# GLA intra-chunk level scores: alternating PSUM banks between consecutive levels and relaxing the PE wait on the DVE

A Trainium2 kernel in raw Bass, reviewed for correctness before it was run.

## The reference

~~~python
import math
import jax, jax.numpy as jnp
from jax import lax
import numpy as np
D_MODEL = 1024
BATCH = 1
SEQ = 1024
DEPTH = 2
DEC_BATCH = 8
DEC_SEQ = 8
PAST_LEN = 2048
PAGE_SIZE = 128
F32 = jnp.float32
N_EVEN = (DEPTH + 1) // 2
N_ODD = DEPTH // 2
GLA_HEADS = 4
GLA_DK = 64
GLA_DV = 128
GLA_GATE_RANK = 16
GLA_TAU = 16.0
GLA_CHUNK = 16
DSA_HEADS = 8
DSA_KV_HEADS = 2
DSA_GROUP = DSA_HEADS // DSA_KV_HEADS
HEAD_DIM = 64
IDX_HEADS = 8
IDX_DIM = 64
DSA_TOPK = 256
DSA_QBLOCK = 128
SWA_HEADS = 16
SWA_KV_HEADS = 4
SWA_GROUP = SWA_HEADS // SWA_KV_HEADS
WINDOW = 128
ROPE_THETA = 150000.0
D_FF = -(-8 * D_MODEL // (3 * 256)) * 256
ALPHA = (2.0 * DEPTH) ** 0.25
BETA = (8.0 * DEPTH) ** -0.25
LN_EPS = 1e-5
RMS_EPS = 1e-6
EVEN_COLS = (GLA_HEADS * GLA_DK, GLA_HEADS * GLA_DK, GLA_HEADS * GLA_DV, GLA_HEADS * GLA_DV, GLA_GATE_RANK,
             DSA_HEADS * HEAD_DIM, DSA_KV_HEADS * HEAD_DIM, DSA_KV_HEADS * HEAD_DIM,
             IDX_HEADS * IDX_DIM, IDX_DIM, IDX_HEADS)
EVEN_MIX = GLA_HEADS * GLA_DV + DSA_HEADS * HEAD_DIM
ODD_COLS = (SWA_HEADS * HEAD_DIM, SWA_KV_HEADS * HEAD_DIM, SWA_KV_HEADS * HEAD_DIM)
ODD_MIX = SWA_HEADS * HEAD_DIM
kernel_name = "hybrid_gla_dsa_swa_deepnorm_step"
def split_cols(h, sizes):
    return jnp.split(h, np.cumsum(sizes)[:-1].tolist(), axis=-1)
def layer_norm(x, g, b):
    xf = x.astype(F32)
    mu = xf.mean(-1, keepdims=True)
    var = jnp.square(xf - mu).mean(-1, keepdims=True)
    return ((xf - mu) * lax.rsqrt(var + LN_EPS) * g + b).astype(x.dtype)
def swiglu(x, w_gu, w_down):
    gate, up = jnp.split(x @ w_gu, 2, axis=-1)
    return (jax.nn.silu(gate) * up) @ w_down
def rope(x, pos):
    half = HEAD_DIM // 2
    inv = ROPE_THETA ** (-jnp.arange(half, dtype=F32) / half)
    ang = pos.astype(F32)[:, None] * inv[None, :]
    cos = jnp.cos(ang)[None, :, None, :]
    sin = jnp.sin(ang)[None, :, None, :]
    x1 = x[..., :half].astype(F32)
    x2 = x[..., half:].astype(F32)
    return jnp.concatenate([x1 * cos - x2 * sin, x2 * cos + x1 * sin], axis=-1).astype(x.dtype)
def gla_chunked(q, k, v, glog, s0):
    B, L, H, DK = q.shape
    DV = v.shape[-1]
    C = math.gcd(L, GLA_CHUNK)
    n = L // C
    q, k, v, glog = [t.reshape(B, n, C, H, t.shape[-1]) for t in (q, k, v, glog)]
    b = jnp.cumsum(glog.astype(F32), axis=2)
    causal = jnp.tril(jnp.ones((C, C), bool))[None, None, :, :, None, None]
    diff = b[:, :, :, None] - b[:, :, None, :]
    decay = jnp.exp(jnp.where(causal, diff, -jnp.inf))
    a = jnp.einsum('bnthd,bnshd,bntshd->bnhts', q, k, decay)
    o_intra = jnp.einsum('bnhts,bnshv->bnthv', a, v)
    q_in = q * jnp.exp(b)
    b_last = b[:, :, -1]
    k_in = k * jnp.exp(b_last[:, :, None] - b)
    kv = jnp.einsum('bnshd,bnshv->bnhdv', k_in, v)
    def step(S, inp):
        qi, dec, kvi = inp
        o = jnp.einsum('bthd,bhdv->bthv', qi, S)
        S = jnp.exp(dec)[..., None] * S + kvi
        return S, o
    S, o_inter = lax.scan(step, s0.astype(F32),
                          (jnp.moveaxis(q_in, 1, 0), jnp.moveaxis(b_last, 1, 0), jnp.moveaxis(kv, 1, 0)))
    o = o_intra + jnp.moveaxis(o_inter, 0, 1)
    return o.reshape(B, L, H, DV), S
def gla_out(o, r, norm_g):
    B, L = o.shape[:2]
    of = o.astype(F32)
    of = of * lax.rsqrt(jnp.mean(of * of, -1, keepdims=True) + RMS_EPS) * norm_g
    return (of.reshape(B, L, -1) * jax.nn.silu(r.astype(F32))).astype(r.dtype)
def indexer_scores(iq, iw, ik):
    dots = jax.nn.relu(jnp.einsum('bqhd,bsd->bqhs', iq, ik).astype(F32))
    return jnp.einsum('bqhs,bqh->bqs', dots, iw.astype(F32))
def dsa_attend(q, k_sel, v_sel, valid):
    B, Q = q.shape[:2]
    qg = q.reshape(B, Q, DSA_KV_HEADS, DSA_GROUP, HEAD_DIM)
    s = jnp.einsum('bqkgd,bqnkd->bqkgn', qg, k_sel).astype(F32) * HEAD_DIM ** -0.5
    s = jnp.where(valid[:, :, None, None, :], s, -jnp.inf)
    p = jax.nn.softmax(s, axis=-1)
    o = jnp.einsum('bqkgn,bqnkd->bqkgd', p.astype(v_sel.dtype), v_sel)
    return o.reshape(B, Q, DSA_HEADS * HEAD_DIM)
def dsa_prompt(q, k, v, iq, ik, iw):
    B, L = q.shape[:2]
    kk = min(DSA_TOPK, L // 4)
    nb = L // DSA_QBLOCK
    blk = lambda t: jnp.moveaxis(t.reshape(B, nb, DSA_QBLOCK, *t.shape[2:]), 1, 0)
    key_pos = jnp.arange(L)
    def one_block(args):
        i, qb, iqb, iwb = args
        t = i * DSA_QBLOCK + jnp.arange(DSA_QBLOCK)
        sc = indexer_scores(iqb, iwb, ik)
        sc = jnp.where((key_pos[None, :] <= t[:, None])[None], sc, -jnp.inf)
        _, idx = lax.top_k(sc, kk)
        ks = jax.vmap(lambda a, j: a[j])(k, idx)
        vs = jax.vmap(lambda a, j: a[j])(v, idx)
        return dsa_attend(qb, ks, vs, idx <= t[None, :, None])
    o = lax.map(one_block, (jnp.arange(nb), blk(q), blk(iq), blk(iw)))
    return jnp.moveaxis(o, 0, 1).reshape(B, L, -1)
def dsa_sample(layer, q, k_new, v_new, iq, ik_new, iw, cache_k, cache_v, cache_idx, page_table):
    Bd, Q = q.shape[:2]
    L = PAST_LEN + Q
    kk = min(DSA_TOPK, L // 4)
    ik_past = cache_idx[layer, page_table].reshape(Bd, PAST_LEN, IDX_DIM)
    ik_all = jnp.concatenate([ik_past, ik_new], axis=1)
    t = PAST_LEN + jnp.arange(Q)
    sc = indexer_scores(iq, iw, ik_all)
    sc = jnp.where((jnp.arange(L)[None, :] <= t[:, None])[None], sc, -jnp.inf)
    _, idx = lax.top_k(sc, kk)
    bidx = jnp.arange(Bd)[:, None, None]
    in_past = (idx < PAST_LEN)[..., None, None]
    ip = jnp.minimum(idx, PAST_LEN - 1)
    phys = page_table[bidx, ip // PAGE_SIZE]
    off = ip % PAGE_SIZE
    inew = jnp.clip(idx - PAST_LEN, 0, Q - 1)
    ks = jnp.where(in_past, cache_k[layer, phys, off], k_new[bidx, inew])
    vs = jnp.where(in_past, cache_v[layer, phys, off], v_new[bidx, inew])
    return dsa_attend(q, ks, vs, idx <= t[None, :, None])
def even_project(x, w_in, gate_w2, gate_b):
    B, L, _ = x.shape
    gq, gk, gv, gr, gg, dq, dk, dv, iq, ik, iw = split_cols(x @ w_in, EVEN_COLS)
    glog = jax.nn.log_sigmoid((gg @ gate_w2 + gate_b).astype(F32)) / GLA_TAU
    gla = (gq.reshape(B, L, GLA_HEADS, GLA_DK) * GLA_DK ** -0.5,
           gk.reshape(B, L, GLA_HEADS, GLA_DK),
           gv.reshape(B, L, GLA_HEADS, GLA_DV),
           gr,
           glog.reshape(B, L, GLA_HEADS, GLA_DK))
    dsa = (dq.reshape(B, L, DSA_HEADS, HEAD_DIM),
           dk.reshape(B, L, DSA_KV_HEADS, HEAD_DIM),
           dv.reshape(B, L, DSA_KV_HEADS, HEAD_DIM),
           iq.reshape(B, L, IDX_HEADS, IDX_DIM),
           ik,
           iw * (IDX_HEADS ** -0.5 * IDX_DIM ** -0.5))
    return gla, dsa
def even_prompt(x, w_in, gate_w2, gate_b, norm_g, w_out):
    (gq, gk, gv, gr, glog), (dq, dk, dv, iq, ik, iw) = even_project(x, w_in, gate_w2, gate_b)
    s0 = jnp.zeros((x.shape[0], GLA_HEADS, GLA_DK, GLA_DV), F32)
    o_gla, S = gla_chunked(gq, gk, gv, glog, s0)
    y_gla = gla_out(o_gla, gr, norm_g)
    y_dsa = dsa_prompt(dq, dk, dv, iq, ik, iw)
    out = jnp.concatenate([y_gla, y_dsa.astype(y_gla.dtype)], axis=-1) @ w_out
    return out, (dk, dv, ik, S)
def even_sample(layer, x, cache_k, cache_v, cache_idx, state_gla, page_table, w_in, gate_w2, gate_b, norm_g, w_out):
    (gq, gk, gv, gr, glog), (dq, dk, dv, iq, ik, iw) = even_project(x, w_in, gate_w2, gate_b)
    o_gla, S = gla_chunked(gq, gk, gv, glog, state_gla[layer])
    y_gla = gla_out(o_gla, gr, norm_g)
    y_dsa = dsa_sample(layer, dq, dk, dv, iq, ik, iw, cache_k, cache_v, cache_idx, page_table)
    out = jnp.concatenate([y_gla, y_dsa.astype(y_gla.dtype)], axis=-1) @ w_out
    return out, (dk, dv, ik, S)
def sink_attend(q, k, v, mask, sinks):
    s = jnp.einsum('bnqkgd,bnckd->bnkgqc', q, k).astype(F32) * HEAD_DIM ** -0.5
    s = jnp.where(mask[None, :, None, None], s, -jnp.inf)
    sink = sinks.astype(F32).reshape(1, 1, SWA_KV_HEADS, SWA_GROUP, 1, 1)
    m = jnp.maximum(s.max(-1, keepdims=True), sink)
    p = jnp.exp(s - m)
    p = p / (p.sum(-1, keepdims=True) + jnp.exp(sink - m))
    return jnp.einsum('bnkgqc,bnckd->bnqkgd', p.astype(v.dtype), v)
def swa_qkv(x, w_in, pos):
    B, L, _ = x.shape
    qh, kh, vh = split_cols(x @ w_in, ODD_COLS)
    q = rope(qh.reshape(B, L, SWA_HEADS, HEAD_DIM), pos)
    k = rope(kh.reshape(B, L, SWA_KV_HEADS, HEAD_DIM), pos)
    v = vh.reshape(B, L, SWA_KV_HEADS, HEAD_DIM)
    return q, k, v
def odd_prompt(x, w_in, sinks, w_out):
    B, L, _ = x.shape
    q, k, v = swa_qkv(x, w_in, jnp.arange(L))
    nb = L // WINDOW
    qb = q.reshape(B, nb, WINDOW, SWA_KV_HEADS, SWA_GROUP, HEAD_DIM)
    kb = k.reshape(B, nb, WINDOW, SWA_KV_HEADS, HEAD_DIM)
    vb = v.reshape(B, nb, WINDOW, SWA_KV_HEADS, HEAD_DIM)
    band = lambda t: jnp.concatenate([jnp.concatenate([jnp.zeros_like(t[:, :1]), t[:, :-1]], axis=1), t], axis=2)
    a = jnp.arange(WINDOW)[None, :, None]
    c = jnp.arange(2 * WINDOW)[None, None, :]
    blk = jnp.arange(nb)[:, None, None]
    mask = (c > a) & (c <= a + WINDOW) & ((blk > 0) | (c >= WINDOW))
    o = sink_attend(qb, band(kb), band(vb), mask, sinks).reshape(B, L, ODD_MIX)
    return o @ w_out, (k[:, -WINDOW:], v[:, -WINDOW:])
def odd_sample(x, buf_k, buf_v, w_in, sinks, w_out):
    Bd, Q, _ = x.shape
    pos = PAST_LEN + jnp.arange(Q)
    q, k, v = swa_qkv(x, w_in, pos)
    kc = jnp.concatenate([buf_k, k], axis=1)
    vc = jnp.concatenate([buf_v, v], axis=1)
    kpos = PAST_LEN - WINDOW + jnp.arange(WINDOW + Q)
    d = pos[:, None] - kpos[None, :]
    mask = ((d >= 0) & (d < WINDOW))[None]
    o = sink_attend(q.reshape(Bd, 1, Q, SWA_KV_HEADS, SWA_GROUP, HEAD_DIM), kc[:, None], vc[:, None], mask, sinks)
    return o.reshape(Bd, Q, ODD_MIX) @ w_out, (kc[:, -WINDOW:], vc[:, -WINDOW:])
def trunk(x, even_fn, odd_fn, ffn_w_gu, ffn_w_down, ln_g, ln_b):
    even_states, odd_states = [], []
    for l in range(DEPTH):
        if l % 2 == 0:
            mix, st = even_fn(l // 2, x)
            even_states.append(st)
        else:
            mix, st = odd_fn(l // 2, x)
            odd_states.append(st)
        h = layer_norm(ALPHA * x + mix, ln_g[l, 0], ln_b[l, 0])
        x = layer_norm(ALPHA * h + swiglu(h, ffn_w_gu[l], ffn_w_down[l]), ln_g[l, 1], ln_b[l, 1])
    ev = [jnp.stack(z) for z in zip(*even_states)]
    od = [jnp.stack(z) for z in zip(*odd_states)]
    return x, ev, od
def setup_inputs(seed: int = 0) -> dict:
    key = jax.random.key(seed)
    ks = iter(jax.random.split(key, 32))
    nrm = lambda shape, scale: jax.random.normal(next(ks), shape, F32) * scale
    n_pages = PAST_LEN // PAGE_SIZE
    n_used = DEC_BATCH * n_pages
    n_pool = n_used + (n_used + 3) // 4
    perm = jax.random.permutation(next(ks), n_pool)
    page_table = perm[:n_used].reshape(DEC_BATCH, n_pages).astype(jnp.int32)
    return {
        "x_prompt": nrm((BATCH, SEQ, D_MODEL), 1.0),
        "x_sample": nrm((DEC_BATCH, DEC_SEQ, D_MODEL), 1.0),
        "cache_k": nrm((N_EVEN, n_pool, PAGE_SIZE, DSA_KV_HEADS, HEAD_DIM), 1.0),
        "cache_v": nrm((N_EVEN, n_pool, PAGE_SIZE, DSA_KV_HEADS, HEAD_DIM), 1.0),
        "cache_idx": nrm((N_EVEN, n_pool, PAGE_SIZE, IDX_DIM), 1.0),
        "state_gla": nrm((N_EVEN, DEC_BATCH, GLA_HEADS, GLA_DK, GLA_DV), 1.0),
        "state_swa_k": nrm((N_ODD, DEC_BATCH, WINDOW, SWA_KV_HEADS, HEAD_DIM), 1.0),
        "state_swa_v": nrm((N_ODD, DEC_BATCH, WINDOW, SWA_KV_HEADS, HEAD_DIM), 1.0),
        "page_table": page_table,
        "w_in_even": nrm((N_EVEN, D_MODEL, sum(EVEN_COLS)), D_MODEL ** -0.5),
        "gla_gate_w2": nrm((N_EVEN, GLA_GATE_RANK, GLA_HEADS * GLA_DK), GLA_GATE_RANK ** -0.5),
        "gla_gate_b": nrm((N_EVEN, GLA_HEADS * GLA_DK), 0.1),
        "gla_norm_g": 1.0 + nrm((N_EVEN, GLA_DV), 0.02),
        "w_out_even": nrm((N_EVEN, EVEN_MIX, D_MODEL), EVEN_MIX ** -0.5 * BETA),
        "w_in_odd": nrm((N_ODD, D_MODEL, sum(ODD_COLS)), D_MODEL ** -0.5),
        "swa_sinks": nrm((N_ODD, SWA_HEADS), 1.0),
        "w_out_odd": nrm((N_ODD, ODD_MIX, D_MODEL), ODD_MIX ** -0.5 * BETA),
        "ffn_w_gu": nrm((DEPTH, D_MODEL, 2 * D_FF), D_MODEL ** -0.5),
        "ffn_w_down": nrm((DEPTH, D_FF, D_MODEL), D_FF ** -0.5 * BETA),
        "ln_g": 1.0 + nrm((DEPTH, 2, D_MODEL), 0.02),
        "ln_b": nrm((DEPTH, 2, D_MODEL), 0.02),
    }
def reference(x_prompt, x_sample, cache_k, cache_v, cache_idx, state_gla, state_swa_k, state_swa_v, page_table,
              w_in_even, gla_gate_w2, gla_gate_b, gla_norm_g, w_out_even, w_in_odd, swa_sinks, w_out_odd,
              ffn_w_gu, ffn_w_down, ln_g, ln_b):
    even_p = lambda i, h: even_prompt(h, w_in_even[i], gla_gate_w2[i], gla_gate_b[i], gla_norm_g[i], w_out_even[i])
    odd_p = lambda i, h: odd_prompt(h, w_in_odd[i], swa_sinks[i], w_out_odd[i])
    even_s = lambda i, h: even_sample(i, h, cache_k, cache_v, cache_idx, state_gla, page_table, w_in_even[i],
                                      gla_gate_w2[i], gla_gate_b[i], gla_norm_g[i], w_out_even[i])
    odd_s = lambda i, h: odd_sample(h, state_swa_k[i], state_swa_v[i], w_in_odd[i], swa_sinks[i], w_out_odd[i])
    y_prompt, (k_p, v_p, idx_p, gla_p), (swk_p, swv_p) = trunk(x_prompt, even_p, odd_p, ffn_w_gu, ffn_w_down, ln_g, ln_b)
    y_sample, (k_s, v_s, idx_s, gla_s), (swk_s, swv_s) = trunk(x_sample, even_s, odd_s, ffn_w_gu, ffn_w_down, ln_g, ln_b)
    return (y_prompt, y_sample, k_p, v_p, idx_p, gla_p, swk_p, swv_p, k_s, v_s, idx_s, gla_s, swk_s, swv_s)
_drawn_inputs = setup_inputs
def setup_inputs(seed=0):
    import zlib
    import numpy as np
    out = dict(_drawn_inputs(seed))
    spreads = {}
    factors = {'gla_norm_g': 31.054,
     'swa_sinks': 8.0,
     'cache_k': 4.07,
     'cache_v': 3.288,
     'cache_idx': 3.466}
    for name, (base, spread) in spreads.items():
        noise = np.random.default_rng([zlib.crc32(name.encode()), seed]).standard_normal(out[name].shape)
        drawn = base * np.exp(spread * noise) if base else spread * noise
        out[name] = __import__('jax').numpy.asarray(drawn.astype(out[name].dtype))
    for name, factor in factors.items():
        out[name] = (out[name] * factor).astype(out[name].dtype)
    return out
~~~

## The kernel before

This version passed the check below.

Parts that the change does not touch are left out, as marked.

~~~python
from contextlib import ExitStack
import math
import concourse.bass as bass
from concourse import mybir
ALU = mybir.AluOpType
ACT = mybir.ActivationFunctionType
AX_X = mybir.AxisListType.X
F32 = mybir.dt.float32
F32R = mybir.dt.float32r
BF16 = mybir.dt.bfloat16
I32 = mybir.dt.int32
U8 = mybir.dt.uint8
P = 128
D = 1024
KD = D // P
SEQ, DEC_BATCH, DEC_SEQ = 1024, 8, 8
NS = DEC_BATCH * DEC_SEQ
NT = SEQ // P
NTOK = SEQ + NS
TILES = NT + 1
ALPHA = 4.0 ** 0.25
LN_EPS, RMS_EPS = 1e-5, 1e-6
GLA_H, DK, DV, TAU = 4, 64, 128, 16.0
HD = 64
W_GQ, W_GK, W_GV, W_GR, W_GG, W_DQ, W_DK, W_DV, W_IQ, W_IK, W_IW, W_END = (
    0, 256, 512, 1024, 1536, 1552, 2064, 2192, 2320, 2832, 2896, 2904)
C_GQ, C_GK, C_GV, C_GR, C_GG, C_IK, C_IW, C_DK, C_DV, C_DQ, C_IQ, C_END = (
    0, 256, 512, 1024, 1536, 1552, 1680, 1688, 1816, 1944, 2456, 2968)
D_FF = 2816
KF = D_FF // P
# ... lines 31 to 36 left out
ODD_CHUNKS = [by_group(0), by_group(512), [(0, 1024, 512)]]
NP = 256
RING = 4
# ... lines 40 to 55 left out
def even_in(nc, st, A, C, O, x_tile, H, Hs):
    dq = halved([by_group(W_DQ)])
    PROJ = [(C_IQ, [(0, W_IQ, NP)]), (C_IQ + NP, [(0, W_IQ + NP, NP)]),
# ... lines 59 to 62 left out
    NCH, NB, CW, ND, NL = len(PROJ), (TILES + 1) // 2, 9, NT // 2, 8
    STAGED = [0, 1, 9, 10, 11]
# ... lines 65 to 67 left out
    HEAD_UNITS = (3, 3, 10)
    LEVEL_UNITS = (2, 3, 1, 1, 2, 2, 1, 1)
# ... lines 70 to 80 left out
    with ExitStack() as ctx:
        sb = lambda n, s, d=F32: ctx.enter_context(nc.sbuf_tensor(f"ine_{n}", s, d))
# ... lines 83 to 87 left out
        w2, gb, ng = sb("w2", [16, 256]), sb("gb", [P, 2]), sb("ng", [P, DV])
        lev, reset, bsel = sb("lev", [P, NL, P], U8), sb("reset", [P, 192]), sb("bsel", [NS, 8])
        ps = ctx.enter_context(nc.psum_tensor("ine_ps", [P, 8, 512], F32))
        w_in, w_split_hi, w_split, block_done = sem("w_in"), sem("w_split_hi"), sem("w_split"), sem("block_done")
# ... lines 92 to 139 left out
        with nc.sbuf_tensor("ine_x", [P, 2, D], F32) as xbuf, nc.Block() as block:
            @block.sync
            def _(sp):
# ... lines 143 to 148 left out
                for dst, src in ((w2[:, :], A["gla_gate_w2"][0]), (ng[:, :], bcast_rows(A["gla_norm_g"], DV)),
                                 (lev[:, :, :], C["levels"]), (reset[:, :], C["reset"]), (bsel[:, :], C["batchsel"])):
                    sp.dma_start(dst, src).then_inc(cin, 16)
                sp.dma_start(gb[:, :], A["gla_gate_b"].rearrange("o (c p) -> p (o c)", p=P),
# ... lines 153 to 162 left out
            def _(pe):
                for i in range(TILES):
                    r = rows(i)
                    pe.wait_ge(x_in[i % 2], 16 * (i // 2 + 1))
                    for h in range(2):
# ... lines 168 to 170 left out
                        for k in range(4):
                            kk = 4 * h + k
                            last = nc.tensor.transpose(ps[:, j % 8, k * P:k * P + r],
                                                       xbuf[0:r, i % 2, kk * P:(kk + 1) * P], st.ident[0:r, 0:r])
                        last.then_inc(t_done, 1)
                pe.wait_ge(x_split, 2 * TILES)
# ... lines 177 to 234 left out
                    split_lo(dve, nc.vector.tensor_tensor, CW, k)
        gsb = lambda n, s, d=F32: ctx.enter_context(nc.sbuf_tensor(f"gla_{n}", s, d))
        gsem = lambda n: st.sem(f"gla_{n}")
        S = gsb("S", [P, 2, DV])
        SS = stage[:, :, :, :].rearrange("p a b c -> p (a b c)").rearrange("p (b r v) -> p b r v", b=DEC_BATCH, r=2)
        qT, kT = gsb("qT", [P, 2, 2, P]), gsb("kT", [P, 2, 2, P])
        ggT = gsb("ggT", [16, P])
        z, az, cs = gsb("z", [P, 2, P]), gsb("az", [P, 2, P]), gsb("cs", [P, 2, P])
        EE = gsb("E", [P, 2, NL + 1, 2, P])
        QM = gsb("QM", [P, NL, 2, P])
        decs = gsb("dec", [P, 2, 2, 8])
        A_sb = gsb("A", [P, 2, 2, P])
        qin, kin, kinT = gsb("qin", [P, 2, 2, P]), gsb("kin", [P, 2, P]), gsb("kinT", [P, 2, P])
        oT, o_sb = gsb("oT", [P, 2, 2, NS]), gsb("o", [P, 2, 2, DV])
        ssq, rs = gsb("ssq", [P, 4]), gsb("rs", [P, 4])
        junk = gsb("junk", [P, DV])
        pair, misc = ps[:, 5:7, :], ps[:, 7, :]
        t_done, t_act, gg_act = gsem("qk_transposed"), gsem("qk_copied"), gsem("gg_copied")
        gg_done, z_done, z_biased = gsem("gg_transposed"), gsem("z_done"), gsem("z_biased")
        az_done, ln_done = gsem("az_done"), gsem("ln_done")
        d_done, e_done, qk_done = gsem("diff_done"), gsem("exp_done"), gsem("scaled_done")
        lev_done, lev_used = gsem("level_done"), gsem("level_used")
        kt_done, kt_act = gsem("kin_transposed"), gsem("kin_copied")
        o_done, o_act, ot_done, ot_act = gsem("o_done"), gsem("o_copied"), gsem("oT_done"), gsem("oT_copied")
        kv_done, kv_used = gsem("kv_done"), gsem("kv_used")
        sq_done, ms_done, rs_done, y_done = gsem("sq_done"), gsem("ms_done"), gsem("rs_done"), gsem("y_done")
        silu_done, gate_done = gsem("silu_done"), gsem("gate_done")
        dch, ach, kb_done = gsem("dve_step"), gsem("act_step"), gsem("kin_masked")
        ss_in, s_out, h_saved = gsem("sample_state_in"), gsem("state_out"), gsem("h_saved")
        kinTb = QM
        def lv(i):
            return NL if i < NT else 4
        lev0 = [0]
        for i in range(TILES):
            lev0.append(lev0[-1] + lv(i))
        half = lambda h: slice(64 * (h % 2), 64 * (h % 2) + 64)
        with nc.Block() as block:
            @block.sync
            def _(sp):
                for out_p, out_s, a, b in ((None, O[8], C_DK, C_DV), (None, O[9], C_DV, C_DQ), (O[4], O[10], C_IK, C_IK + HD)):
                    if out_p is not None:
                        sp.dma_start(out_p.rearrange("o b t d -> (o b t) d").rearrange("(i p) c -> p i c", p=P),
                                     H[:, :, a:b]).then_inc(kept, 16)
                for c in range(CW, NCH):
                    if c > CW:
                        load_w(sp, c)
                    if c > CW:
                        for b in range(ND):
                            sp.wait_ge(late_evac, NB * (c - 1 - CW) + b + 1)
                            store_stage(sp, c - 1, b)
                for b in range(ND):
                    sp.wait_ge(late_evac, NB * (NCH - 1 - CW) + b + 1)
                    store_stage(sp, NCH - 1, b)
                sp.wait_ge(late_evac, NB * (NCH - CW))
                for out_s, a, b in ((O[8], C_DK, C_DV), (O[9], C_DV, C_DQ), (O[10], C_IK, C_IK + HD)):
                    fl = "o b t k d -> (o b t) (k d)" if len(out_s.shape) == 5 else "o b t d -> (o b t) d"
                    sp.dma_start(out_s.rearrange(fl), Hs[0:NS, a:b]).then_inc(kept, 16)
                for q in range(4):
                    sp.wait_ge(st_out[q], 16 * (len(STAGED) + 2))
                for hf in range(2):
                    sp.dma_start(SS[64 * hf:64 * hf + 64, :, :, :],
                                 A["state_gla"][0].rearrange("b (r f) d v -> f d b r v", f=2)[hf]).then_inc(ss_in, 16)
                for i in range(NT):
                    sp.wait_ge(y_done, i + 1)
                    sp.dma_start(st.h_dram[i * P:(i + 1) * P, 0:C_DK - C_GR], H[:, i, C_GR:C_DK]).then_inc(h_saved, 16)
                sp.wait_ge(kv_used, NT)
                for hf in range(2):
                    sp.dma_start(O[5][0, 0].rearrange("(r f) d v -> f d r v", f=2)[hf],
                                 S[64 * hf:64 * hf + 64, :, :]).then_inc(s_out, 16)
                sp.wait_ge(kv_used, NT + DEC_BATCH)
                for hf in range(2):
                    sp.dma_start(O[11][0].rearrange("b (r f) d v -> f d b r v", f=2)[hf],
                                 SS[64 * hf:64 * hf + 64, :, :, :]).then_inc(s_out, 16)
# ... lines 308 to 311 left out
            def _(pe):
                def projection_units():
                    for c in range(CW, NCH):
                        for k in range(KD):
                            pe.wait_ge(w_split, KD * c + k + 1)
                            for u in range(NB):
                                if k == 0 and c > CW:
                                    pe.wait_ge(late_evac, NB * (c - 1 - CW) + u + 1)
                                for i in range(2 * u, min(2 * u + 2, TILES)):
                                    last = block_products(c, k, i, ps[0:rows(i), u, (i % 2) * NP:(i % 2) * NP + NP])
                                if k == KD - 1:
                                    last.then_inc(bank_done, 1)
                                elif u == NB - 1:
                                    last.then_inc(block_done, 1)
                                yield
                units = projection_units()
                def project(n):
                    for _ in range(n):
                        next(units)
                def gate_inputs(i):
                    r = rows(i)
                    nc.tensor.transpose(misc[0:16, 256:256 + r], tile_of(i)[0:r, C_GG:C_GG + 16], st.ident[0:r, 0:r]).then_inc(gg_done, 1)
                def gates(i):
                    r = rows(i)
                    pe.wait_ge(gg_act, i + 1)
                    for p in range(2):
                        last = nc.tensor.matmul(misc[:, p * P:p * P + r], w2[:, p * P:(p + 1) * P], ggT[:, 0:r],
                                                start=True, stop=True)
                    last.then_inc(z_done, 1)
                def qk_transposes(i):
                    r, T = rows(i), tile_of(i)
                    pe.wait_ge(z_biased, i + 1)
                    for p in range(2):
                        nc.tensor.transpose(misc[:, p * P:p * P + r], T[0:r, C_GQ + p * P:C_GQ + (p + 1) * P], st.ident[0:r, 0:r])
                        last = nc.tensor.transpose(misc[:, (2 + p) * P:(2 + p) * P + r], T[0:r, C_GK + p * P:C_GK + (p + 1) * P],
                                                   st.ident[0:r, 0:r])
                    last.then_inc(t_done, 1)
                def level(i, l):
                    r, s, g = rows(i), i % 2, lev0[i] + l
                    if g >= 1:
                        pe.wait_ge(lev_used, g)
                    if l == 0:
                        pe.wait_ge(t_act, i + 1)
                        if i >= 1:
                            pe.wait_ge(o_act, i)
                    if l == 1:
                        pe.wait_ge(qk_done, i + 1)
                    for h in range(GLA_H):
                        kk = kT[half(h), s, h // 2, 0:r] if l == 0 else EE[half(h), s, l, h // 2, 0:r]
                        qq = qT[half(h), s, h // 2, 0:r] if l == 0 else QM[half(h), l, h // 2, 0:r]
                        last = nc.tensor.matmul(pair[0:r, h % 2, (h // 2) * P:(h // 2) * P + r], kk, qq, start=True, stop=True)
                    last.then_inc(lev_done, 1)
                def kin_transposes(i):
                    r = rows(i)
                    pe.wait_ge(qk_done, i + 1)
                    if i >= 1:
                        pe.wait_ge(kv_used, i)
                    for p in range(2):
                        last = nc.tensor.transpose(misc[0:r, p * P:(p + 1) * P], kin[:, p, 0:r], st.ident[:, :])
                    last.then_inc(kt_done, 1)
                def outputs(i):
                    r, T = rows(i), tile_of(i)
                    pe.wait_ge(lev_used, lev0[i + 1])
                    if i >= 1:
                        pe.wait_ge(kv_used, i)
                    for h in range(GLA_H):
                        o = pair[0:r, h % 2, (h // 2) * DV:(h // 2 + 1) * DV]
                        nc.tensor.matmul(o, A_sb[0:r, h % 2, h // 2, 0:r], T[0:r, C_GV + h * DV:C_GV + (h + 1) * DV],
                                         start=True, stop=False)
                        if i < NT:
                            last = nc.tensor.matmul(o, qin[half(h), i % 2, h // 2, 0:r], S[half(h), h // 2, :],
                                                    start=False, stop=True)
                        else:
                            last = nc.tensor.matmul(o, oT[:, h % 2, h // 2, :], st.ident[:, :], start=False, stop=True)
                    last.then_inc(o_done, 1)
                def state_products(i, kin_of):
                    T = tile_of(i)
                    for p in range(2):
                        last = nc.tensor.matmul(misc[:, p * 256:(p + 1) * 256], kin_of(p),
                                                T[0:rows(i), C_GV + 256 * p:C_GV + 256 * p + 256], start=True, stop=True)
                    last.then_inc(kv_done, 1)
                gate_inputs(0)
                project(HEAD_UNITS[0])
                gates(0)
                project(HEAD_UNITS[1])
                qk_transposes(0)
                project(HEAD_UNITS[2])
# ... lines 399 to 420 left out
                for l in range(1, lv(NT)):
                    level(NT, l)
                pe.wait_ge(lev_used, lev0[NT + 1])
                pe.wait_ge(ss_in, 32)
                for h in range(GLA_H):
                    for b in range(DEC_BATCH):
                        last = nc.tensor.matmul(pair[:, h % 2, (h // 2) * NS + 8 * b:(h // 2) * NS + 8 * b + 8],
                                                SS[half(h), b, h // 2, :], qin[half(h), NT % 2, h // 2, 8 * b:8 * b + 8],
                                                start=True, stop=True)
# ... lines 430 to 438 left out
            def _(act):
# ... lines 440 to 468 left out
                def qk_copies(i):
                    r = rows(i)
                    act.wait_ge(t_done, i + 1)
                    if i >= 2:
                        act.wait_ge(lev_used, lev0[i - 1])
                        act.wait_ge(qk_done, i - 1)
                    mv = misc.rearrange("p (a t) -> p a t", a=4)
# ... lines 476 to 487 left out
                def output_squares(i):
# ... lines 489 to 492 left out
                    for hf in range(2):
                        ins = nc.scalar.copy(o_sb[0:r, hf, :, :], pair[0:r, hf, 0:2 * DV].rearrange("p (a v) -> p a v", a=2))
                        if hf == 0:
                            link(ins)
# ... lines 497 to 541 left out
                for hf in range(2):
                    nc.scalar.copy(oT[:, hf, :, :], pair[:, hf, 0:2 * NS].rearrange("p (h t) -> p h t", h=2)).then_inc(ot_act, 1)
                output_squares(NT)
                inverse_rms(NT)
            @block.gpsimd
            def _(pool):
# ... lines 548 to 553 left out
                def gate(i):
                    r = rows(i)
                    pool.wait_ge(silu_done, i + 1)
                    g4 = tile_of(i)[0:r, C_GR:C_GR + 512].rearrange("p (h v) -> p h v", h=4)
                    nc.gpsimd.tensor_tensor(g4, g4, ng[0:r, :].unsqueeze(1).to_broadcast([r, 4, DV]), ALU.mult).then_inc(gate_done, 1)
                projection(sum(HEAD_UNITS))
                for i in range(NT):
# ... lines 561 to 565 left out
                pool.wait_ge(kt_act, NT + 1)
                pool.wait_ge(lev_used, lev0[NT + 1])
                for b in range(DEC_BATCH):
                    nc.gpsimd.tensor_scalar(kinTb[0:NS, b, :, :], kinT[0:NS, :, :], bsel[0:NS, b:b + 1], None,
                                            ALU.mult).then_inc(kb_done, 1)
            @block.vector
            def _(dve):
# ... lines 573 to 585 left out
                def sums(i):
# ... lines 587 to 596 left out
                    link(nc.vector.tensor_copy(dec, cs[:, :, T0 - 1:r:T0] if i == NT else
                                               cs[:, :, r - 1:r].to_broadcast([P, 2, 8])))
                    nc.vector.tensor_tensor(
                        E[:, 0, :, 0:r].rearrange("p a (b t) -> p a b t", b=nb0),
                        dec[:, :, 0:nb0].unsqueeze(3).to_broadcast([P, 2, nb0, T0]),
                        cs[:, :, 0:r].rearrange("p a (b t) -> p a b t", b=nb0), ALU.subtract)
                    nc.vector.tensor_copy(E[:, NL, :, 0:r], cs[:, :, 0:r])
                def differences(i, l0, l1):
                    r, E = rows(i), EE[:, i % 2]
                    for l in range(l0, l1):
                        L = 2 ** (l - 1)
                        c3 = cs[:, :, 0:r].rearrange("p a (b f t) -> p a b f t", f=2, t=L)
                        e3 = E[:, l, :, 0:r].rearrange("p a (b f t) -> p a b f t", f=2, t=L)
                        nb = r // (2 * L)
                        anchor = c3[:, :, :, 0, L - 1:L].to_broadcast([P, 2, nb, L])
                        nc.vector.tensor_tensor(e3[:, :, :, 0, :], anchor, c3[:, :, :, 0, :], ALU.subtract)
                        ins = nc.vector.tensor_tensor(e3[:, :, :, 1, :], c3[:, :, :, 1, :], anchor, ALU.subtract)
                    if l1 == lv(i):
                        ins.then_inc(d_done, 1)
                def decayed(i):
                    r, n, E = rows(i), lv(i), EE[:, i % 2]
                    dve.wait_ge(e_done, i + 1)
                    dve.wait_ge(t_act, i + 1)
                    q, k = qT[:, i % 2], kT[:, i % 2]
                    nc.vector.tensor_tensor(kin[:, :, 0:r], E[:, 0, :, 0:r], k[:, :, 0:r], ALU.mult)
                    nc.vector.tensor_tensor(qin[:, i % 2, :, 0:r], E[:, NL, :, 0:r], q[:, :, 0:r], ALU.mult)
                    for p in range(2):
                        qb = q[:, p:p + 1, 0:r].to_broadcast([P, n - 1, r])
                        kb = k[:, p:p + 1, 0:r].to_broadcast([P, n - 1, r])
                        link(nc.vector.tensor_tensor(QM[:, 1:n, p, 0:r], E[:, 1:n, p, 0:r], qb, ALU.mult))
                        ins = nc.vector.tensor_tensor(E[:, 1:n, p, 0:r], E[:, 1:n, p, 0:r], kb, ALU.mult)
                    ins.then_inc(qk_done, 1)
                def take_level(i, l):
                    r, g = rows(i), lev0[i] + l
                    dve.wait_ge(lev_done, g + 1)
                    if g >= 1:
                        dve.wait_ge(lev_used, g)
                    for hf in range(2):
                        ins = nc.vector.copy_predicated(
                            A_sb[0:r, hf, :, 0:r], lev[0:r, l:l + 1, 0:r].to_broadcast([r, 2, r]),
                            pair[0:r, hf, 0:2 * P].rearrange("s (h t) -> s h t", h=2)[:, :, 0:r])
                    ins.then_inc(lev_used, 1)
                def decay_state(i, state, b):
                    dec = decs[:, i % 2]
                    for h in range(GLA_H):
                        c0 = (h // 2) * 256 + (h % 2) * DV
                        ins = nc.vector.scalar_tensor_tensor(
                            out=state[half(h), h // 2, :], in0=state[half(h), h // 2, :],
                            scalar=dec[half(h), h // 2, b:b + 1], in1=misc[half(h), c0:c0 + DV],
                            op0=ALU.mult, op1=ALU.add)
                    ins.then_inc(kv_used, 1)
                def mean_square(i):
                    r = rows(i)
                    dve.wait_ge(sq_done, i + 1)
                    nc.vector.tensor_scalar(ssq[0:r, :], ssq[0:r, :], 1.0 / DV, RMS_EPS, ALU.mult, ALU.add).then_inc(ms_done, 1)
                def gated_output(i):
                    r, T = rows(i), tile_of(i)
                    dve.wait_ge(rs_done, i + 1)
                    dve.wait_ge(gate_done, i + 1)
                    for h in range(GLA_H):
                        gr = T[0:r, C_GR + h * DV:C_GR + (h + 1) * DV]
                        ins = nc.vector.scalar_tensor_tensor(out=gr, in0=o_sb[0:r, h % 2, h // 2, :], scalar=rs[0:r, h:h + 1],
                                                             in1=gr, op0=ALU.mult, op1=ALU.mult)
                    ins.then_inc(y_done, 1)
                link(nc.vector.memset(A_sb[:, :, :, :], 0.0))
                link(nc.vector.memset(S[:, :, :], 0.0))
                bias(0)
                clip(0)
                sums(0)
                differences(0, 1, NL)
                decayed(0)
                for i in range(NT):
                    n = lv(i + 1)
                    for l in range(NL):
                        take_level(i, l)
                        if l == 0 and i >= 1:
                            mean_square(i - 1)
# ... lines 674 to 687 left out
                    decay_state(i, S, 0)
                link(nc.vector.memset(A_sb[0:NS, :, :, 0:NS], 0.0))
                take_level(NT, 0)
                mean_square(NT - 1)
# ... lines 692 to 700 left out
TOPK = 256
NEG = -1e30
TAKEN = -3e38
AS = HD ** -0.5
IWS = 512.0 ** -0.5
def dsa_out(nc, st, A, C, O, YTs, hT):
    HEADS = [(kv, g) for g in range(4) for kv in range(2)]
    NH, NO, RING_T, RING_X = len(HEADS), TILES, 4, 4
# ... lines 709 to 736 left out
    XN = 3
# ... lines 738 to 746 left out
    with ExitStack() as ctx:
        sb = lambda n, s, d=F32: ctx.enter_context(nc.sbuf_tensor(f"dsa_{n}", s, d))
        sem = lambda n: st.sem(f"dsa_{n}")
        HT, V = sb("H", [P, RING_T, C_END - W0]), sb("V", [P, NT, P])
        KT, IKT = sb("KT", [P, SEQ]), sb("IKT", [P, SEQ])
# ... lines 752 to 762 left out
        X, YT = sb("X", [P, RING_X, D]), sb("YT", [P, 2, KD, P])
        stats, mv, rstd = sb("stats", [P, NO, 12]), sb("mv", [P, NO, 2]), sb("rstd", [P, NO, 1])
        ps = ctx.enter_context(nc.psum_tensor("dsa_ps", [P, 8, 512], F32))
# ... lines 766 to 784 left out
        with nc.Block() as block:
# ... lines 786 to 818 left out
            def _(pe):
# ... lines 820 to 823 left out
                def bank7(u):
# ... lines 825 to 827 left out
                    if u[0] == "iq":
                        T = tile(u[1])
# ... lines 830 to 832 left out
                    elif u[0] == "keys":
                        T = tile(u[1])
# ... lines 835 to 837 left out
                    elif u[0] == "q":
                        T = tile(u[1])
# ... lines 840 to 895 left out
                def x_transposes(j):
                    r = rows(out_tile[j])
                    pe.wait_ge(norm_done, j + 1)
                    for hf in range(2):
                        slot_free(("x", j, hf))
                        for k in range(4):
                            kk = 4 * hf + k
                            last = nc.tensor.transpose(bank(("x", j, hf))[:, k * P:k * P + r],
                                                       X[0:r, j % RING_X, kk * P:(kk + 1) * P], st.ident[0:r, 0:r])
                        last.then_inc(t_done, 1)
                def hold_clock(i, n):
# ... lines 907 to 1024 left out
            def _(dve):
# ... lines 1026 to 1067 left out
                def top_round(t, k):
                    L = (t + 1) * P
# ... lines 1070 to 1087 left out
                for i in range(NT):
# ... lines 1089 to 1105 left out
                    for kv in range(2):
                        ins = nc.vector.tensor_tensor(
                            T[:, col(C_DQ) + kv * 256:col(C_DQ) + (kv + 1) * 256].rearrange("p (g d) -> p g d", g=4),
                            ps[:, 6, kv * 256:(kv + 1) * 256].rearrange("p (g d) -> p g d", g=4),
                            rs[:, kv::2].unsqueeze(2).to_broadcast([P, 4, HD]), ALU.mult)
                    ins.then_inc(y_done, 1)
                    reciprocal_deviation(i)
# ... lines 1113 to 1116 left out
PAGES = 16
PAST = PAGES * P
LK = PAST + DEC_SEQ
CHUNKS = [(0, 512), (512, 512), (1024, 512), (1536, 512), (2048, 8)]
def dsa_sample(nc, st, A, C, O, Hs, XT):
    NB, NP_ = DEC_BATCH, DEC_BATCH // 2
    scr_w = nc.dram_tensor("scratch_iw", (NS, 8), F32, kind="Internal").ap()
    scr_y = nc.dram_tensor("scratch_y", (NS, 512), F32, kind="Internal").ap()
    n_pool = A["cache_k"].shape[1]
    with ExitStack() as ctx:
        sb = lambda n, s, d=F32: ctx.enter_context(nc.sbuf_tensor(f"smp_{n}", s, d))
# ... lines 1128 to 1146 left out
        ps = ctx.enter_context(nc.psum_tensor("smp_ps", [P, 8, 512], F32))
# ... lines 1148 to 1424 left out
class LayerNorm:
    def __init__(self, st, ctx, tag, l, which, X, A):
# ... lines 1427 to 1429 left out
        sb = lambda n, s: ctx.enter_context(nc.sbuf_tensor(f"{tag}_{n}", s, F32))
# ... lines 1431 to 1464 left out
TOKC = [(0, 384), (384, 384), (768, 320)]
NF = 256
def ffn_up(nc, st, w, tag, h_hi, h_lo, aT, hT):
    w_v = w.rearrange("(k p) n -> p k n", p=P)
    with ExitStack() as ctx:
        sem = lambda n: st.sem(f"{tag}_{n}")
        raw = ctx.enter_context(nc.sbuf_tensor(f"{tag}_raw", [P, 2, KD, P], F32))
        w_hi = ctx.enter_context(nc.sbuf_tensor(f"{tag}_whi", [P, 2, KD, P], F32R))
        w_lo = ctx.enter_context(nc.sbuf_tensor(f"{tag}_wlo", [P, 2, KD, P], F32R))
        sg = ctx.enter_context(nc.sbuf_tensor(f"{tag}_sg", [P, 3, 384], F32))
        ps = ctx.enter_context(nc.psum_tensor(f"{tag}_ps", [P, 3, 2, 512], F32))
# ... lines 1476 to 1569 left out
def ffn_down(nc, st, A, l, tag, aT, XT, y_out, place=None):
    NCH, NB, RAW, AG = D // NF, (TILES + 1) // 2, 8, 8
    LAST = NCH - 1
# ... lines 1573 to 1579 left out
    NG = len(groups)
    with ExitStack() as ctx:
        sb = lambda n, s, d=F32: ctx.enter_context(nc.sbuf_tensor(f"{tag}_{n}", s, d))
# ... lines 1583 to 1586 left out
        ps = ctx.enter_context(nc.psum_tensor(f"{tag}_ps", [P, 8, 512], F32))
# ... lines 1588 to 1610 left out
        with nc.Block() as block:
# ... lines 1612 to 1624 left out
            def _(pe):
# ... lines 1626 to 1641 left out
                def transposes(i):
                    pe.wait_ge(ln.norm_done, i + 1)
                    for h in range(2):
# ... lines 1645 to 1647 left out
                        for k in range(4):
                            kk = 4 * h + k
                            last = nc.tensor.transpose(ps[:, 6 + j % 2, k * P:k * P + r], X[0:r, i, kk * P:(kk + 1) * P],
                                                       st.ident[0:r, 0:r])
                        last.then_inc(t_done, 1)
# ... lines 1653 to 1783 left out
SQ, SK, SV = 0, 1024, 1280
SCOLS = 1536
def odd_in_projection(nc, st, C, w, XT, H):
    tag = "ino"
    chunks = halved(ODD_CHUNKS)
    NCH, NB = len(chunks), (TILES + 1) // 2
    ROT = SV // NP
    landed = [16 * sum(len(chunks[d]) for d in range(c + 1)) for c in range(NCH)]
    w_v = w.rearrange("(k p) n -> p k n", p=P)
    with ExitStack() as ctx:
        sb = lambda n, s, d=F32, **kw: ctx.enter_context(nc.sbuf_tensor(f"{tag}_{n}", s, d, **kw))
# ... lines 1795 to 1800 left out
        ps = ctx.enter_context(nc.psum_tensor(f"{tag}_ps", [P, 8, 512], F32))
# ... lines 1802 to 1814 left out
        with nc.Block() as block:
# ... lines 1816 to 1871 left out
            def _(dve):
                def rotate_cos(c, b):
                    wait_evac(dve, NB * c + b)
                    for i in range(2 * b, min(2 * b + 2, TILES)):
                        if c >= 1:
                            dve.wait_ge(rot_done, TILES * (c - 1) + i + 1)
                        nc.vector.tensor_tensor(xc[0:rows(i), i, :, :, :].rearrange("p h f d -> p (h f) d"),
                                                lanes(i, c).rearrange("p h f d -> p (h f) d"),
                                                cs[0:rows(i), i:i + 1, :].to_broadcast([rows(i), 8, 32]), ALU.mult).then_inc(rot_c, 1)
                for c in range(NCH):
                    for k in range(KD):
# ... lines 1883 to 1899 left out
            def _(pool):
                pool.wait_ge(cin, 32)
                for c in range(ROT):
                    for i in range(TILES):
# ... lines 1904 to 1909 left out
                        nc.gpsimd.tensor_tensor(xs[0:r, n % 2, :, :, :].rearrange("p h f d -> p (h f) d"),
                                                x4.rearrange("p h f d -> p (h f) d"),
                                                sn[0:r, i:i + 1, :].to_broadcast([r, 8, 32]), ALU.mult).then_inc(rot_s, 1)
                        pool.wait_ge(rot_s, n + 1)
                        pool.wait_ge(rot_c, n + 1)
# ... lines 1915 to 1917 left out
def swa_out(nc, st, A, C, O, H, YTs, hT):
    NU, NO = 4, TILES
# ... lines 1920 to 1942 left out
    with ExitStack() as ctx:
        sb = lambda n, s, d=F32: ctx.enter_context(nc.sbuf_tensor(f"odd_{n}", s, d))
        sem = lambda n: st.sem(f"odd_{n}")
        wbuf, gb = sb("w", [P, 2, KD, 512]), sb("gb", [P, 2, D])
        X = sb("X", [P, 4, D])
# ... lines 1948 to 1953 left out
        ps = ctx.enter_context(nc.psum_tensor("odd_ps", [P, 8, 512], F32))
# ... lines 1955 to 1971 left out
        with nc.Block() as block:
# ... lines 1973 to 1999 left out
            def _(pe):
# ... lines 2001 to 2004 left out
                def q_and_k(i):
                    T = H[:, i, :]
# ... lines 2007 to 2019 left out
                def scores(i, u):
# ... lines 2021 to 2029 left out
                    for v in range(2):
                        nc.tensor.matmul(o2[v].rearrange("p (a n) -> p a n", a=2), identb[:, :],
                                         band[:, k0:k0 + w].unsqueeze(1).to_broadcast([P, 2, w]), start=True, stop=False,
                                         skip_group_check=True)
                    for g2 in range(2):
# ... lines 2035 to 2085 left out
                def x_transposes(j):
                    r = rows(out_tile[j])
                    pe.wait_ge(norm_done, j + 1)
                    for hf in range(2):
                        slot_free(("x", j, hf))
                        for k in range(4):
                            kk = 4 * hf + k
                            last = nc.tensor.transpose(bank(("x", j, hf))[:, k * P:k * P + r],
                                                       X[0:r, j % 4, kk * P:(kk + 1) * P], st.ident[0:r, 0:r])
                        last.then_inc(t_done, 1)
                pe.wait_ge(const_ready, 1)
# ... lines 2097 to 2208 left out
            def _(dve):
# ... lines 2210 to 2236 left out
                def normalise(i, m):
# ... lines 2238 to 2243 left out
                    for v in range(2):
                        r4 = rs[:, i % 2, m8].rearrange("p (b v g) -> p b v g", b=2, v=2)[:, :, v, :]
                        ins = nc.vector.tensor_tensor(
                            H[:, i, SQ + 512 * m + 256 * v:SQ + 512 * m + 256 * v + 256].rearrange("p (b g d) -> p b g d", b=2, g=2),
                            ps[:, 6, 256 * v:256 * v + 256].rearrange("p (b g d) -> p b g d", b=2, g=2),
                            r4.unsqueeze(3).to_broadcast([P, 2, 2, HD]), ALU.mult)
                    ins.then_inc(y_done, 1)
                def residual(j, c):
# ... lines 2252 to 2297 left out
def swa_sample(nc, st, A, C, O, H, XT):
    NB, NK = DEC_BATCH, P + DEC_SEQ
    scr = nc.dram_tensor("scratch_ys", (NS, D), F32, kind="Internal").ap()
    T = H[:, NT, :]
    with ExitStack() as ctx:
        sb = lambda n, s, d=F32: ctx.enter_context(nc.sbuf_tensor(f"sws_{n}", s, d))
# ... lines 2304 to 2313 left out
        ps = ctx.enter_context(nc.psum_tensor("sws_ps", [P, 8, 512], F32))
# ... lines 2315 to 2321 left out
        with nc.Block() as block:
# ... lines 2323 to 2421 left out
            def _(dve):
# ... lines 2423 to 2441 left out
                for kv in range(4):
                    r, v = slice(32 * kv, 32 * kv + 32), kv % 2
                    ins = nc.vector.tensor_tensor(
                        yq[r, :, :], ps[r, 0:2, :].rearrange("p c (b d) -> p (c b) d", b=4)[:, :, v * HD:(v + 1) * HD],
                        rs[r, :].unsqueeze(2).to_broadcast([32, NB, HD]), ALU.mult)
                ins.then_inc(y_done, 1)
def even_end(nc, st, A, hT, hs, y_out):
    at = ExitStack()
    hs.close()
    h_lo = hs.enter_context(nc.sbuf_tensor("h0_lo", [P, KD, NTOK], F32R))
    h_hi = hs.enter_context(nc.sbuf_tensor("h0_hi", [P, KD, NTOK], F32R))
    aT = at.enter_context(nc.sbuf_tensor("aT0", [P, KF, NTOK], F32, side="right"))
# ... lines 2454 to 2457 left out
    XT = place.enter_context(nc.sbuf_tensor("XT_odd", [P, KD, NTOK], F32, side="right"))
    with ExitStack() as rest_of_a:
        rest_of_a.enter_context(nc.sbuf_tensor("aT0_rest", [P, KF - KD, NTOK], F32, side="right"))
# ... lines 2461 to 2463 left out
def rest(nc, st, A, C, O, hT, hs):
# ... lines 2465 to 2470 left out
    with ExitStack() as mix:
        H = mix.enter_context(nc.sbuf_tensor("H1", [P, TILES, SCOLS], F32))
        odd_in_projection(nc, st, C, A["w_in_odd"][0], XT, H)
        place.close()
        hT = hs.enter_context(nc.sbuf_tensor("hT_odd", [P, KD, NTOK], F32, side="right"))
        YTs = mix.enter_context(nc.sbuf_tensor("YT_sample", [P, KD, NS], F32))
# ... lines 2477 to 2482 left out
    h_lo = hs.enter_context(nc.sbuf_tensor("h1_lo", [P, KD, NTOK], F32R, side="right"))
    h_hi = hs.enter_context(nc.sbuf_tensor("h1_hi", [P, KD, NTOK], F32R, side="right"))
    aT = at.enter_context(nc.sbuf_tensor("aT1", [P, KF, NTOK], F32))
# ... lines 2486 to 2490 left out
class State:
    def __init__(self, nc, ctx):
        self.nc, self.ctx = nc, ctx
        self.x_dram = nc.dram_tensor("scratch_x", (NTOK, D), F32, kind="Internal").ap()
        self.h_dram = nc.dram_tensor("scratch_h", (SEQ, C_END - C_GR), F32, kind="Internal").ap()
        self.phase_sems = []
    def sem(self, name):
        s = self.nc.alloc_semaphore(name=name)
# ... lines 2499 to 2504 left out
    def sbuf(self, name, shape, dt=F32):
        return self.ctx.enter_context(self.nc.sbuf_tensor(name, shape, dt))
def build(nc, A, C, O):
    with ExitStack() as ctx:
# ... lines 2509 to 2521 left out
        with ExitStack() as mix:
            Hs = mix.enter_context(nc.sbuf_tensor("Hs", [P, C_END], F32))
            with ExitStack() as mixp:
                H = mixp.enter_context(nc.sbuf_tensor("H", [P, NT, C_DK], F32))
                even_in(nc, st, A, C, O, x_rows, H, Hs)
                st.end_phase()
            YTs = ys.enter_context(nc.sbuf_tensor("YT_sample0", [P, KD, NS], F32, side="right"))
# ... lines 2529 to 2531 left out
        hT = hs.enter_context(nc.sbuf_tensor("hT_even", [P, KD, NTOK], F32))
# ... lines 2533 to 2536 left out
_INS = ["x_prompt", "x_sample", "cache_k", "cache_v", "cache_idx", "state_gla", "state_swa_k", "state_swa_v",
        "page_table", "w_in_even", "gla_gate_w2", "gla_gate_b", "gla_norm_g", "w_out_even", "w_in_odd", "swa_sinks",
        "w_out_odd", "ffn_w_gu", "ffn_w_down", "ln_g", "ln_b"]
_OUTS = [(1, 1024, 1024), (8, 8, 1024), (1, 1, 1024, 2, 64), (1, 1, 1024, 2, 64), (1, 1, 1024, 64), (1, 1, 4, 64, 128),
         (1, 1, 128, 4, 64), (1, 1, 128, 4, 64), (1, 8, 8, 2, 64), (1, 8, 8, 2, 64), (1, 8, 8, 64), (1, 8, 4, 64, 128),
         (1, 8, 128, 4, 64), (1, 8, 128, 4, 64)]
def shape_constants():
    import numpy as np
    c = {"ident": np.eye(128, dtype=np.float32)}
    s, t = np.arange(128)[:, None], np.arange(128)[None, :]
    lev = [(s == t)]
    for n in range(7):
        L = 2 ** n
        lev.append((s // (2 * L) == t // (2 * L)) & (s // L % 2 == 0) & (t // L % 2 == 1))
    c["levels"] = np.stack(lev, 1).astype(np.uint8)
    reset = np.ones((128, 192), np.float32)
    reset[:, 128:192:8] = 0.0
# ... lines 2554 to 2558 left out
    sp = np.zeros((64, 4, 128), np.float32)
    for pair in range(4):
        for r in range(128):
            sp[(2 * pair + r // 64) * 8 + r % 8, pair, r] = 1.0
    c["spread"] = sp
    gat = np.zeros((64, 8, 64), np.float32)
# ... lines 2565 to 2578 left out
def kernel(**inputs):
# ... lines 2580 to 2585 left out
    for name in _INS:
        a = _np.ascontiguousarray(inputs[name])
        arrays[f"in_{name}_dram"] = a
        A[name] = nc.dram_tensor(f"in_{name}_dram", a.shape, _mybir.dt.from_np(a.dtype), kind="ExternalInput").ap()
    for name, a in shape_constants().items():
        a = _np.ascontiguousarray(a)
        arrays[f"const_{name}"] = a
        C[name] = nc.dram_tensor(f"const_{name}", a.shape, _mybir.dt.from_np(a.dtype), kind="ExternalInput").ap()
    for i, shape in enumerate(_OUTS):
        O.append(nc.dram_tensor(f"out_{i}_dram", shape, F32, kind="ExternalOutput").ap())
# ... lines 2596 to 2599 left out
~~~

## The change

The level products of the GLA phase used both banks of `pair` for every level, so the PE could not start level g until the DVE had merged level g-1 into `A_sb`. The change packs all four heads of one level into a single bank chosen by `g % 2` through `level_bank(g)`. The PE then waits only for level g-2, so its matmuls for one level overlap the DVE's `copy_predicated` of the previous one. Output layout, masks and semaphore counts stay as they were.

~~~diff
--- before.py
+++ after.py
@@ -267,8 +267,10 @@
         lev0 = [0]
         for i in range(TILES):
             lev0.append(lev0[-1] + lv(i))
         half = lambda h: slice(64 * (h % 2), 64 * (h % 2) + 64)
+        def level_bank(g):
+            return pair[:, g % 2, :].rearrange("s (f h t) -> s f h t", f=2, h=2)
         with nc.Block() as block:
             @block.sync
             def _(sp):
                 for out_p, out_s, a, b in ((None, O[8], C_DK, C_DV), (None, O[9], C_DV, C_DQ), (O[4], O[10], C_IK, C_IK + HD)):
@@ -347,10 +349,10 @@
                                                    st.ident[0:r, 0:r])
                     last.then_inc(t_done, 1)
                 def level(i, l):
                     r, s, g = rows(i), i % 2, lev0[i] + l
-                    if g >= 1:
-                        pe.wait_ge(lev_used, g)
+                    if g >= 2:
+                        pe.wait_ge(lev_used, g - 1)
                     if l == 0:
                         pe.wait_ge(t_act, i + 1)
                         if i >= 1:
                             pe.wait_ge(o_act, i)
@@ -358,9 +360,9 @@
                         pe.wait_ge(qk_done, i + 1)
                     for h in range(GLA_H):
                         kk = kT[half(h), s, h // 2, 0:r] if l == 0 else EE[half(h), s, l, h // 2, 0:r]
                         qq = qT[half(h), s, h // 2, 0:r] if l == 0 else QM[half(h), l, h // 2, 0:r]
-                        last = nc.tensor.matmul(pair[0:r, h % 2, (h // 2) * P:(h // 2) * P + r], kk, qq, start=True, stop=True)
+                        last = nc.tensor.matmul(level_bank(g)[0:r, h % 2, h // 2, 0:r], kk, qq, start=True, stop=True)
                     last.then_inc(lev_done, 1)
                 def kin_transposes(i):
                     r = rows(i)
                     pe.wait_ge(qk_done, i + 1)
@@ -631,11 +633,10 @@
                     dve.wait_ge(lev_done, g + 1)
                     if g >= 1:
                         dve.wait_ge(lev_used, g)
                     for hf in range(2):
-                        ins = nc.vector.copy_predicated(
-                            A_sb[0:r, hf, :, 0:r], lev[0:r, l:l + 1, 0:r].to_broadcast([r, 2, r]),
-                            pair[0:r, hf, 0:2 * P].rearrange("s (h t) -> s h t", h=2)[:, :, 0:r])
+                        ins = nc.vector.copy_predicated(A_sb[0:r, hf, :, 0:r], lev[0:r, l:l + 1, 0:r].to_broadcast([r, 2, r]),
+                                                        level_bank(g)[0:r, hf, :, 0:r])
                     ins.then_inc(lev_used, 1)
                 def decay_state(i, state, b):
                     dec = decs[:, i % 2]
                     for h in range(GLA_H):
~~~

## The check

The check is the build for the chip, then a run in the instruction-level simulator with its race detector on. The run must end, and the outputs must be finite and agree with the reference within bounds. The ways it can end:

A. it passes
B. a data race: two accesses to the same memory (SBUF, PSUM or DRAM) that nothing orders, a PSUM bank conflict among them
C. a semaphore race: a wait that different increments can meet, or an increment or clear that is not ordered with a wait and can change what the wait sees
D. deadlock or hang: instructions wait on each other for ever, whether the build finds the cycle, the simulator stops, or the run times out
E. NaN or inf turns up in an output or on the way
F. wrong values: finite, but they differ from the reference by more than the check allows
G. a read of memory that was never written or still holds another tile's data, or an access out of bounds
H. the build refuses the kernel: no space, an operand or instruction that the hardware rules do not allow, or a check of the builder such as low-precision accumulation
I. the chip stops the program with an error

## The review, before the run

**Layout.** `pair[:, g % 2, :]` has 512 fp32 columns, split as f=2, h=2, t=128. The PE writes head h at column `(h % 2) * 256 + (h // 2) * 128`. The DVE reads `[0:r, hf, :, 0:r]`, shape [r, 2, r], which matches `A_sb[0:r, hf, :, 0:r]` and the broadcast mask. Four 128-column blocks fill exactly one 2 KiB bank. For the sample tile r=64, so only written columns are read. Safe.

**Accumulation bits.** Each product has `start=True, stop=True`. A later start in the bank clears bits, not data, and nothing accumulates afterwards. Safe.

**Reuse of a level bank.** Level g writes bank g%2, last used by level g-2. `take_level` for g-2 brings `lev_used` to g-1, and the PE waits `lev_used >= g - 1`. For g=0 and g=1 no earlier level used the bank. While the DVE reads level g-1, the PE writes the other bank. Safe between PE and DVE.

**Tile boundary.** `outputs(i)` writes both banks after `lev_used >= lev0[i + 1]`. `level(i+1, 0)` waits on `o_act`, and level 1 follows it in PE order, so both banks are evacuated first. The sample products also wait for `lev0[NT + 1]` = 68. Safe.

**Semaphores.** `lev_done` rises once per level from the PE and `lev_used` once per level from the DVE, each in order. Every awaited value has one producing increment. The new wait is weaker, so it adds no deadlock.

**SBUF operands.** Level 0 is held by `t_act` and later levels by `qk_done`. `QM` is single-buffered. Its rewrite by `decayed(i+1)` should follow the last `take_level` of tile i, which waits for that tile's last `lev_done`. That call is not shown, but running the PE earlier does not weaken this order.

**Bank 7 (`misc`).** `gate_inputs` has no wait of its own. The old `lev_used >= g` could also have ordered it after `decay_state` of the previous tile. After level 1 the new wait no longer implies that; after level 2 it does again. `kin_transposes(i)` waits `kv_used >= i` and may cover the gap, but the PE loop is not shown. A small risk.

**PE against PE in one bank: the place of least trust.** `half(h)` puts even heads on partitions 0-63 and odd heads on 64-127. The four products therefore have K=64 and alternate between row tiles 0 and 64.

Before, `pair[0:r, h % 2, ...]` sent the two row tiles to different banks: heads 0 and 2 to bank 5, heads 1 and 3 to bank 6. Now `level_bank(g)[0:r, h % 2, h // 2, 0:r]` sends all four to one bank. With r=128, all four quadrants are written by both row tiles. No wait or full-array matmul stands between h=0 and h=1.

The Trainium skill's page "PSUM — Partial Sum Buffer" says different row tiles must not access one bank at the same time. It reports a measured collision from four fp32 columns per matmul; here there are 128 (64 on the sample tile). The skill's page "TensorE: Matmul & The Clock Gate" says matmuls in distinct row groups run concurrently, about 4 ns apart. Disjoint columns do not help, because the conflict is per bank and quadrant.

The rest of the kernel keeps row tiles apart. The sample state product uses `pair[:, h % 2, ...]` although its 256 columns would fit in one bank. The SWA scores use `o2[v]`. In `outputs`, full-K products sit between the half-K ones, which likely keeps those apart too.

If the detector treats row-tiled matmuls as concurrent, it reports a PSUM bank conflict at the first level. If it treats the PE as strictly serial, the values are right and the kernel passes.

**Numerics.** The operands and merge order are unchanged.

Chances: A 39%, B 53%, C 1%, D 1%, E 1%, F 2%, G 1%, H 1%, I 1%.

Forecast: B.

## The result

The version failed with a data race.

~~~text
PsumBankConflict: PSUM bank conflict (core 0): PE WRITE(ine_ps) and the earlier PE WRITE(ine_ps) both use PSUM bank 5, partitions 0-31, and nothing orders them: the earlier instruction is PE instruction #2123 and engine PE is only synchronized with PE instructions through #2056. PSUM collision: two Tensor Engine matmuls from different row tiles (stationary operands at SBUF partitions 0 and 64, tiling mode 64x128) write the same PSUM bank quadrant (partitions 0-127 and 0-127) without ordering. The PE array runs different row tiles of one tiling mode concurrently; on trn2 this is NRT error 1004 (PSUM_COLLISION) at 4 or more fp32 columns per matmul and silently wrong sums at 1-2 columns. Order the two with a semaphore wait, or put them on different banks. (neuron-cc's scheduler fences such pairs, in a pass concourse does not run; Tile serializes the accesses to each PSUM bank.)
Prior Instruction I-2995 :  PE Matmult wait:S[gla_qk_copied]>=1 out=[dt.float32@ine_ps_set+2560:[[4096, 128], [1, 128]]] in=[dt.float32@gla_qT_set:[[512, 64], [1, 128]], dt.float32@gla_kT_set:[[512, 64], [1, 128]]] start_tensor_calc=True stop_tensor_calc=True tile_size=(64, 128) tile_position=(0, 0) 
Current Instruction I-2996 :  PE Matmult out=[dt.float32@ine_ps_set+2816:[[4096, 128], [1, 128]]] in=[dt.float32@gla_qT_set+32768:[[512, 64], [1, 128]], dt.float32@gla_kT_set+32768:[[512, 64], [1, 128]]] start_tensor_calc=True stop_tensor_calc=True tile_size=(64, 128) tile_position=(64, 0) 
~~~

## Why

**The fault.** The change moves the four products of a level into one PSUM bank, while those products still come from two different row tiles of the PE array.

`half = lambda h: slice(64 * (h % 2), 64 * (h % 2) + 64)` places the operands of heads 0 and 2 on SBUF partitions 0-63 and those of heads 1 and 3 on 64-127. Each product has K=64, so the heads alternate between row tile 0 and row tile 64.

Before, the output was `pair[0:r, h % 2, (h // 2) * P:(h // 2) * P + r]`. The bank followed head parity, and so followed the row tile: of the level products, bank 5 took only those of row tile 0 and bank 6 only those of row tile 64.

After, it is `level_bank(g)[0:r, h % 2, h // 2, 0:r]`, where `level_bank` picks `pair[:, g % 2, :]`. The bank follows the level, and `h % 2` now picks only columns. Both row tiles write one bank.

**How the message arises.** The prior matmul waits for `gla_qk_copied` >= 1. That semaphore is `t_act`, waited on as `t_act, i + 1` under `if l == 0`, so the call is `level(0, 0)`, with g=0.

Its output offset is 2560 = 5 × 512: bank 5, column 0, head 0. The current matmul writes 2816 = 2560 + 256: bank 5, column 256, head 1. Its operand offset 32768 = 64 × 512 is partition 64.

The tile positions are (0, 0) and (64, 0), both of size (64, 128). Both outputs cover 128 partitions, so they share every quadrant. Nothing in the head loop orders the two. The columns are disjoint, but the rule goes by bank and quadrant.

Head 2 follows head 1 with a switch back to row tile 0, and head 3 follows head 2 with another switch to row tile 64. Every level has the pattern; the run reported the first pair.

**What is not involved.** The relaxed wait, `pe.wait_ge(lev_used, g - 1)`, plays no part in the reported pair. Both matmuls lie in one call, and at g=0 neither version waits on `lev_used`. The `copy_predicated` read agrees with the new layout.

**Repair.** None is shown. The repair with a run behind it is to restore all three parts: the parity bank in `level`, the matching read in `take_level`, and `lev_used >= g`. That is the version before, which passed. Restoring the bank map alone is not enough: with the weaker wait the PE could overwrite banks that the DVE is still reading for the previous level.

To keep the overlap, issue heads 0, 2, 1, 3, put an increment of a new semaphore on head 2's matmul, and have the PE wait for it before head 1. This leaves one switch of row tile per level, ordered by completion. Within a tile the next user of the same bank, level g+2, waits for `lev_used` to reach g+1, which follows the DVE's read of level g; after the last levels `outputs` waits for `lev0[i + 1]`. This orders the level writes and so should cure the reported fault, at the price of a PE stall in each level. Not run.

**Not settled.** The run stopped at the first conflict. It does not show whether later accesses, such as `gate_inputs` writing `misc` under the weaker wait, are also unordered.

## On a chip

Yes, it would do harm. The Trainium skill's page "PSUM — Partial Sum Buffer" reports that two TensorE writes from different row tiles of one tiling mode into one bank and quadrant raise error 1004 at four or more fp32 columns per matmul, and the first colliding pair here has 128. This kernel itself was not run on a chip.

## The review in hindsight

The review was right. The deciding step was to read `half(h)` as a choice of row tile and then ask which bank each row tile reaches: "Before, `pair[0:r, h % 2, ...]` sent the two row tiles to different banks", and now `level_bank(g)` sends all four products to one. It named the exact pair, h=0 and h=1, at the first level, and ruled out disjoint columns as a defence.

One remark rests on the wrong ground. It says `outputs` is protected because "full-K products sit between the half-K ones". What separates them is the bank: in `outputs` it follows `h % 2`, so within one call the half-K products of the two row tiles do not share a bank. That is the same separation the change removed from `level`.

The 39% left on a pass rested on whether the checker treats PE matmuls as serial. No code line decided that.

## What to carry to other kernels

When a change moves matmul outputs to other PSUM banks, list for each product the start partition of its operands and its K as well as its bank. Products with K=64 at partitions 0 and 64 are, in one tiling mode, different row tiles that can run concurrently, so where they write the same quadrants they need different banks, or a semaphore wait or an explicit drain between them. Issue order on the PE and disjoint columns do not separate them. A bank index that looks like mere layout, such as `h % 2`, may be what keeps row tiles apart.
